# A change to a kernel

A Trainium2 kernel in raw Bass. Each change is traced through the code before it is run; then its result is given, and at the end why.

## The inputs

From the reference program:

~~~python
D_MODEL = 1024
BATCH = 1
SEQ = 256
DEPTH = 2
HEAD_DIM = 64
MOBA_HEADS = 8
SB_HEADS = 8
MOBA_WIDTH = MOBA_HEADS * HEAD_DIM
SB_WIDTH = SB_HEADS * HEAD_DIM
ATTN_IN = 3 * (MOBA_WIDTH + SB_WIDTH)
ATTN_OUT = MOBA_WIDTH + SB_WIDTH
MOBA_BLOCK = 256
MOBA_TOPK = 3
MOBA_Q_CHUNK = 32
SB_Q_BLOCK = 128
ROPE_THETA = 500000.0
ROPE_DIMS = HEAD_DIM // 4
GDN_HEADS = 8
GDN_HEAD_DIM = 128
GDN_WIDTH = GDN_HEADS * GDN_HEAD_DIM
GDN_IN = 4 * GDN_WIDTH + 2 * GDN_HEADS
GDN_CONV = 4
GDN_CHUNK = 64
FFN_HIDDEN = -(-8 * D_MODEL // (3 * 256)) * 256
N_EVEN = (DEPTH + 1) // 2
N_ODD = DEPTH // 2
EPS = 1e-6
CTX_LEN = 256
GRID_W = 64
D_FF = 2816
N_MOD = 9
D_MIX = 1024
F_GROUPS = 4
F_GROUP_DIM = 64
F_W = F_GROUPS * F_GROUP_DIM
CONV_HEADS = 4
CONV_HEAD_DIM = 64
CONV_W = CONV_HEADS * CONV_HEAD_DIM
CONV_K = 3
MLA_HEADS = 8
QK_NOPE = 64
QK_ROPE = 32
V_DIM = 64
Q_LORA = 384
KV_LORA = 256
MLA_OUT = MLA_HEADS * V_DIM
ROPE_BASE = 10000.0
AXIS_ROPE = QK_ROPE // 2
Q_BLOCK = 128
def setup_inputs(seed=0):
    out = dict(first_inputs(seed))
    for name, value in second_inputs(seed + 1).items():
        if name != "x":
            out[name + "_2"] = value
    return out
def setup_inputs(seed=0):
    import zlib
    import numpy as np
    out = dict(_drawn_inputs(seed))
    spreads = {}
    factors = {'norm_mix_g': 2.749,
     'gdn_norm_g': 4.95,
     'ctx_2': 3.817,
     'ffn1_norm_2': 8.0,
     'mix_norm_2': 5.676,
     'q_norm_2': 38.927,
     'kv_norm_2': 41.057,
     'ffn2_norm_2': 42.153,
     'final_norm_2': 8.129}
    for name, (base, spread) in spreads.items():
        noise = np.random.default_rng([zlib.crc32(name.encode()), seed]).standard_normal(out[name].shape)
        drawn = base * np.exp(spread * noise) if base else spread * noise
        out[name] = jnp.asarray(drawn.astype(out[name].dtype))
    for name, factor in factors.items():
        out[name] = (out[name] * factor).astype(out[name].dtype)
    return out
~~~

## The kernel

This version passes the check below. Parts that the changes do not touch are left out, as marked.

~~~python
from contextlib import ExitStack
import numpy as np
import concourse.bass as bass
from concourse import mybir
F32 = mybir.dt.float32
F32R = mybir.dt.float32r
I32 = mybir.dt.int32
ACT = mybir.ActivationFunctionType
ALU = mybir.AluOpType
AX_X = mybir.AxisListType.X
P = 128
D = 1024
KD = D // P
T = 256
NT = T // P
FFN = 2816
EPS = 1e-6
NEG = -1e30
HEADS = 8
# ... lines 20 to 22 left out
MLA_QK = 96
MLA_SCALE = float(MLA_QK) ** -0.5
F_DIM = 64
ROPE_THETA = 500000.0
MOD1, MOD2 = 6, 9
# ... lines 28 to 33 stand in the diff
def constants():
    p = np.arange(P)[:, None]
    f = np.arange(P)[None, :]
# ... lines 37 to 42 stand in the diff
        b = 1 << n
        c[f"merge{n}"] = ((p // b) % 2 == 0) * (f // b == p // b + 1) * 1.0
    late = np.where(f <= p, 0.0, NEG)
    c["causal"] = np.concatenate([late, np.zeros((P, P)), late], 1)
    strict = (p < f) * 1.0
    valid = np.concatenate([strict, np.ones((P, P)), strict], 1)
    c["valid"] = valid
    c["invalid"] = np.where(valid > 0, 0.0, NEG)
    swap = np.zeros((P, P))
    inv = np.zeros((P, 1))
    half = DH // 8
    freq = (np.float32(ROPE_THETA) ** (-np.arange(half, dtype=np.float32) * np.float32(2.0) / np.float32(2 * half))).astype(np.float32)
# ... lines 55 to 66 left out
    for axis, where in ((0, t // 64), (1, t % 64)):
        for d in range(8):
            a, b = 64 + 16 * axis + d, 64 + 16 * axis + 8 + d
            ang = (where.astype(np.float32) * inv2[d]).astype(np.float32)
            swap2[b, a] = -1.0
            swap2[a, b] = 1.0
            cos[a] = cos[b] = np.cos(ang)
            sin[a] = sin[b] = np.sin(ang)
# ... lines 75 to 77 left out
    w = 2 * np.pi * (np.outer(np.arange(F_DIM), np.arange(F_DIM)) % F_DIM) / F_DIM
    norm = 1.0 / np.sqrt(F_DIM * T)
    z = np.zeros((F_DIM, F_DIM))
    cd, sd = np.cos(w) * norm, np.sin(w) * norm
    c["dft_d"] = np.concatenate([np.block([[cd, z], [z, cd]]), np.block([[sd, z], [z, sd]])], 1)
# ... lines 83 to 90 stand in the diff
        cols.append(a)
    table = np.ascontiguousarray(np.concatenate(cols, 1).astype(np.float32))
    return table, at
VECTOR_TILES = (
# ... lines 95 to 99 left out
def vector_columns():
    at = {}
    for n, rows in enumerate(VECTOR_TILES):
        col = n * P
# ... lines 104 to 107 left out
class Linear:
# ... lines 109 to 117 left out
            return self.loads[j]
        if b is None:
            b, j = j // BODY, j % BODY
        return [(0, b * self.stride + self.offsets[j], P)]
# ... lines 122 to 128 stand in the diff
            st.append(Linear("swiglu", (w_in, layer), KD, 2 * nf, tokens, offsets=cols, stride=2 * P, ada=hosts[2 * n]))
            st.append(Linear("residual", (w_out, layer), nf, KD, tokens, row0=f0 * P, source="a", gate=norm,
                             last=n == len(FFN_PARTS) - 1, first=n == 0, ada=hosts[2 * n + 1]))
    m1, m2 = "first", "second"
    st += [("norm", "mod", ("mix", 0), T),
           Linear("project", ("attn_w_in", 0), KD, 24, T, ada=(m1, 4, 6)),
           ("attention",),
           Linear("residual", ("attn_w_out", 0), KD, KD, T, source="h", gate=("mix", 0), last=True, first=True, ada=(m1, 10, 2)),
# ... lines 137 to 233 left out
def build(nc, dram, out, stages):
    tiles = number(stages)
    table, const_at = constants()
    vec_at = vector_columns()
    with ExitStack() as stack:
        def sb(name, shape, dt=F32):
            return stack.enter_context(nc.sbuf_tensor(name, shape, dt))
        def sem(name):
            return stack.enter_context(nc.semaphore(name))
# ... lines 243 to 249 left out
        ada_raw = sb("ada_raw", [P, 2, 2, HALF])
        ada_acc = sb("ada_acc", [P, 2, HALF])
        mod1 = sb("mod1", [P, 2 * MOD1 * KD])
        mod2 = sb("mod2", [P, 2, 2 * MOD2 * KD])
        consts = sb("consts", [P, table.shape[1]])
        vec = sb("vec", [P, 4 * P])
        cond = sb("cond", [P, 3 * KD])
        coef = sb("coef", [P, 2, 4, KD])
        ssq = sb("ssq", [P, 2 * T])
        sq = sb("sq", [P, 2, 2 * T])
        rstd = sb("rstd", [P, 2 * T])
        tmp = sb("tmp", [P, 4, T])
        heads_c = sb("heads_c", [P, 2, HEADS])
        base = nc.sbuf_base
        limit = nc.sbuf_usable_end
        def at(name, kib, shape, dt=F32):
            offset = (base + 63) // 64 * 64 + int(kib * 1024)
            size = int(np.prod(shape[1:])) * 4
            assert offset + size <= limit, (name, offset + size - limit)
            return nc.alloc_sbuf_tensor_at(name, shape, dt, offset=offset)
        a_hi = at("a_hi", 0, [P, KD, 2 * T], F32R)
        a_lo = at("a_lo", 16, [P, KD, 2 * T], F32R)
        silu_g = at("silu_g", 32, [P, 2, 2 * T])
        a_f = at("a_f", 36, [P, 2, 2 * T])
        x_in = at("x_in", 0, [P, 2, D])
        ctx_in = at("ctx_in", 8, [P, 2, D])
# ... lines 276 to 281 stand in the diff
        v_tok = at("v_tok", 33, [P, NT, D])
        sc = at("sc", 41, [P, 2, 3 * P])
        scn = at("scn", 44, [P, 2, 3 * P])
        pr = at("pr", 47, [P, 2, 3 * P])
# ... lines 286 to 289 left out
        gates = at("gates", 35, [P, 8, 2, HEADS])
# ... lines 291 to 315 left out
        qh = at("qh", 0, [P, HEADS, 2 * T])
        kv = at("kv", 48, [P, HEADS, 2 * T])
        v_tok2 = at("v_tok2", 16, [P, 4, HEADS * DH])
        rot2 = at("rot2", 24, [P, 2, T])
        p2 = at("p2", 28, [P, 2, 2, 2 * T])
        pt2 = at("pt2", 36, [P, 2, 4, T])
        stat2 = at("stat2", 44, [P, 16, 8])
        ps = stack.enter_context(nc.psum_tensor("ps", [P, 8, 2 * T], F32))
        def const(name, k=None):
# ... lines 325 to 331 stand in the diff
        s_cond = sem("conditions_ready")
        s_xT = sem("input_block_transposed")
        s_xcopy = sem("input_block_copied")
        s_ang = sem("angles_ready")
        s_rope = sem("rope_tables_ready")
        s_raw = [sem(f"raw_tile_loaded_{k}") for k in range(RING)]
        s_hi = sem("tile_hi_written")
        s_lo = sem("tile_lo_written")
        s_tile = sem("tile_multiplied")
        s_evac = sem("tile_result_taken")
        s_ada_in = [sem(f"modulation_rows_loaded_{k}") for k in range(2)]
        s_ada_use = sem("modulation_rows_used")
        s_ada_T = sem("modulation_sums_transposed")
        s_mod = sem("modulation_columns_written")
        s_silu = sem("silu_done")
        s_ahi = sem("hidden_hi_written")
        s_alo = sem("hidden_lo_written")
        s_sq = sem("residual_squared")
        s_ssq = sem("square_sums_ready")
        s_ssT = sem("square_sums_over_partitions")
        s_rstd = sem("rstd_ready")
        s_nt = sem("normed_block_ready")
        s_nhi = sem("normed_block_hi_written")
        s_h = sem("h_block_written")
        s_conv = sem("conv_tap_added")
        s_outT = sem("output_block_transposed")
        s_outc = sem("output_copied")
        s_out = sem("output_stored")
        act_chain, dve_chain, pool_chain = sem("scalar_step"), sem("vector_step"), sem("gpsimd_step")
        done = {}
        def event(name):
            if name not in done:
                done[name] = sem(name)
            return done[name]
# ... lines 366 to 378 left out
        def over_bodies(eng, lin, turns, emit, first=0):
# ... lines 380 to 416 left out
        def attention_tensor(pe, st):
            mm, tr = nc.tensor.matmul, nc.tensor.transpose
            pe.wait_ge(s_evac, tiles_before(st))
            pe.wait_ge(s_mod, units_before(st))
            pe.wait_ge(s_rope, 2)
            for j in range(4):
                mm(ps[:, j, :], const("swap"), blk(2 * j, 2), start=True, stop=True).then_inc(event("rotated"), 1)
# ... lines 424 to 478 left out
        def attention_scalar(act, st):
            for m in range(4):
                act.wait_ge(event("values_turned"), m + 1)
                dst = v_tok[:, :, 2 * m * P:(2 * m + 2) * P].rearrange("p t (i n) -> p i t n", i=2)
                nc.scalar.copy(dst, ps[:, 4 + m, :].rearrange("p (i t n) -> p i t n", i=2, t=NT)).then_inc(event("v_tok_written"), 1)
            def exps(u):
# ... lines 485 to 490 left out
                else:
                    link(act, nc.scalar.activation(p, s, ACT.Abs), "act")
                    link(act, nc.scalar.activation(p, p, ACT.Exp, scale=-1.0), "act")
                    nc.scalar.activation(p, p, ACT.Ln, bias=1.0).then_inc(event("exps"), 1)
            def out_weights(u):
                if u < 8:
                    act.wait_ge(event("middle"), u + 1)
                    nc.scalar.copy(pt[:, u % 2], ps[:, 2 + u % 2, 0:3 * P]).then_inc(event("weights_out"), 1)
# ... lines 499 to 501 left out
            for i in range(18):
# ... lines 503 to 506 left out
                if i >= 3 and i % 2:
                    b = (i - 3) // 2
                    act.wait_ge(event("pair_attended"), b + 1)
                    nc.scalar.copy(h_hi[:, b, 0:T], ps[:, 4 + b % 2, 0:T]).then_inc(event("att_hi"), 1)
        def attention_vector(dve, st):
            V = nc.vector
            for j in range(8):
# ... lines 514 to 516 left out
                V.tensor_tensor(blk(j), blk(j), rot[:, j % 2], ALU.add).then_inc(event("roped"), 1)
# ... lines 518 to 529 left out
            def probabilities(u):
# ... lines 531 to 536 left out
                else:
                    link(dve, V.scalar_tensor_tensor(out=p, in0=s, scalar=0.0, in1=p, op0=ALU.max, op1=ALU.add), "dve")
                    V.tensor_tensor(p, p, const("valid"), ALU.mult).then_inc(event("probs"), 1)
# ... lines 540 to 554 left out
        def attention_gpsimd(pool, st):
            pool.wait_ge(s_rope, 2)
            for j in range(8):
                pool.wait_ge(event("rotated"), j // 2 + 1)
                nc.gpsimd.tensor_tensor(blk(j), blk(j), rope[:, 0, :], ALU.mult).then_inc(event("rope_cos_part"), 1)
            for u in range(8, 16):
# ... lines 561 to 563 left out
                nc.gpsimd.tensor_tensor(scn[:, u % 2], sc[:, u % 2], const("invalid"), ALU.add).then_inc(event("sb_masked"), 1)
# ... lines 565 to 568 left out
        def delta_tensor(pe, st):
            mm, tr = nc.tensor.matmul, nc.tensor.transpose
# ... lines 571 to 575 left out
            for j in range(8):
# ... lines 577 to 579 left out
                mm(ps[:, 2 + j % 2, :], ones, sq[:, j % 2], start=True, stop=True).then_inc(event("qk_sums"), 1)
# ... lines 581 to 664 left out
        def delta_scalar(act, st):
            A = nc.scalar.activation
            act.wait_ge(s_silu, delta_silus(st))
            act.wait_ge(event("ab_copied"), 1)
            A(gates[:, 3], gates[:, 1], ACT.Sigmoid).then_inc(event("beta_ready"), 1)
# ... lines 670 to 672 left out
            A(gates[:, 2], gates[:, 2], ACT.Ln, bias=1.0).then_inc(event("gate_logs"), 1)
            for j in range(8):
                if j >= 2:
                    act.wait_ge(event("qk_sums"), j - 1)
                A(sq[:, j % 2], blk(2 * j, 2), ACT.Square).then_inc(event("qk_squared"), 1)
# ... lines 678 to 680 left out
            for j in range(8):
                act.wait_ge(event("qk_logs"), j + 1)
                A(qk_r[:, j], qk_r[:, j], ACT.Exp, scale=-0.5).then_inc(event("qk_rstd"), 1)
            act.wait_ge(event("g_cumulated"), 1)
            A(gates[:, 2], gates[:, 1], ACT.Exp)
            A(gates[:, 4], gates[:, 0], ACT.Exp).then_inc(event("gate_exps"), 1)
            for G in range(2):
                for gr in (2 * G, 2 * G + 1):
                    act.wait_ge(event("decay_logs"), gr + 1)
                    A(q_g[:, gr % 2], ps[:, 0, :].rearrange("p (i c n) -> p i c n", i=2, c=2)[:, :, 1, :], ACT.Exp)
                    A(d_e[:], d_c[:], ACT.Exp).then_inc(event("decays"), 1)
                for level in range(7):
                    for s in range(2):
# ... lines 694 to 697 left out
                        nc.scalar.copy(inv_t[:, s], ps[:, s, :].rearrange("p (m n) -> p m n", m=4)).then_inc(event("merge_bx_copied"), 1)
                for gr in (2 * G, 2 * G + 1):
                    act.wait_ge(event("delta_out"), gr + 1)
                    A(o_sq[:], ps[:, 4, :], ACT.Square).then_inc(event("delta_squared"), 1)
                    act.wait_ge(event("delta_sums"), gr + 1)
                    link(act, A(o_r[:], ps[:, 5, :], ACT.Ln, scale=1.0 / GD, bias=const("eps")), "act")
                    A(o_r[:], o_r[:], ACT.Exp, scale=-0.5).then_inc(event("delta_rstd"), 1)
                    act.wait_ge(event("delta_gated"), gr + 1)
                    nc.scalar.copy(h_hi[:, 2 * gr:2 * gr + 2, 0:T], o_sq[:].rearrange("p (b n) -> p b n", b=2)).then_inc(event("delta_hi"), 1)
        def qk_log(act, j):
            act.wait_ge(event("qk_sums"), j + 1)
            nc.scalar.activation(qk_r[:, j], ps[:, 2 + j % 2, :], ACT.Ln, bias=const("eps")).then_inc(event("qk_logs"), 1)
# ... lines 710 to 739 left out
                    V.tensor_scalar(d_a[:, m], const("upto"), gates[:, 6, c, h:h + 1], None, ALU.mult)
# ... lines 741 to 749 left out
                link(dve, V.tensor_tensor(d_e[:], d_e[:], spread(const("upto"), 4), ALU.mult), "dve")
# ... lines 751 to 807 left out
        def delta_gpsimd(pool, st):
            for G in range(2):
                for level in range(7):
                    for s in range(2):
# ... lines 812 to 815 left out
                        nc.gpsimd.tensor_tensor(inv_m[:, s], inv_l[:, s], spread(const(f"merge{level}"), 4), ALU.mult).then_inc(event("merge_masked"), 1)
        def mixer_base(st):
            return 0 if st[1] == 0 else 1
        def mixer_tensor(pe, st):
# ... lines 820 to 836 left out
            for i, tokens in ((0, 2 * T), (1, n_s * T)):
                pe.wait_ge(event("latents_squared"), nb + i + 1)
                mm(ps[:, 4 + i, 0:tokens], ones, sq[:, i, 0:tokens], start=True, stop=True).then_inc(event("latent_sums"), 1)
            mm(ps[:, 6, 0:T], const("swap2"), proj2[:, 13, 0:T], start=True, stop=True).then_inc(event("k_rotated"), 1)
# ... lines 841 to 851 left out
        def mixer_scalar(act, st):
# ... lines 853 to 855 left out
            def fourier_out(i):
                f, c = i % 2, i // 2
                act.wait_ge(event("fourier_done"), b + i + 1)
                nc.scalar.copy(h_hi[:, f, cols(c)], ps[:, 2 + i % 2, 0:T]).then_inc(event("mixed_hi"), 1)
            for i in range(2 * n_s):
# ... lines 861 to 863 left out
                nc.scalar.copy(fm[:, i % 2], ps[:, i % 2, :].rearrange("p (t n) -> p t n", t=NT)).then_inc(event("fourier_copied"), 1)
# ... lines 865 to 867 left out
            for i, (tokens, width) in enumerate(((2 * T, 256), (n_s * T, 384))):
                act.wait_ge(event("latent_sums"), nb + i + 1)
                link(act, nc.scalar.activation(rstd[:, 0:tokens], ps[:, 4 + i, 0:tokens], ACT.Ln, scale=1.0 / width, bias=const("eps")), "act")
                nc.scalar.activation(rstd[:, 0:tokens], rstd[:, 0:tokens], ACT.Exp, scale=-0.5).then_inc(event("latent_rstd"), 1)
                lb = lat_base(st)
                for k, (blk_, dst, c) in enumerate(latent_parts(n_s)[i]):
                    n = lb + (0 if i == 0 else 4) + k
                    act.wait_ge(event("latent_scaled"), n + 1)
                    nc.scalar.copy(lat_hi[:, dst, cols(c)], tmp[:, n % 4]).then_inc(event("latent_hi"), 1)
            for f in range(2):
                act.wait_ge(event("conv_mixed"), nb + f + 1)
                nc.scalar.copy(h_hi[:, 2 + f, 0:n_s * T], cv[:, f, 0:n_s * T]).then_inc(event("conv_hi"), 1)
# ... lines 880 to 948 left out
        def mla_tensor(pe, st):
            mm, tr = nc.tensor.matmul, nc.tensor.transpose
            units, b0, L = mla_units(st), mla_base(st), mixer_base(st)
            pe.wait_ge(s_evac, tiles_before(st))
            for h in range(HEADS):
                if h >= 4:
                    pe.wait_ge(event("q_roped"), 8 * L + h - 3)
                mm(ps[:, h % 4, 0:T], const("swap2")[0:MLA_QK], qh[0:MLA_QK, h, 0:T], start=True, stop=True).then_inc(event("q_rotated"), 1)
# ... lines 957 to 1002 left out
        def mla_scalar(act, st):
            units, b0, L = mla_units(st), mla_base(st), mixer_base(st)
            for h in range(HEADS):
                act.wait_ge(event("v2_turned"), 8 * L + h + 1)
                v = ps[:, 4 + h % 2, :].rearrange("p (t n) -> p t n", t=4)[:, :, DH:P]
                nc.scalar.copy(v_tok2[:, :, h * DH:(h + 1) * DH], v).then_inc(event("v_tok2_written"), 1)
                nc.scalar.copy(kv[DH:MLA_QK, h, :], proj2[DH:MLA_QK, 13, :]).then_inc(event("keys_whole"), 1)
            n = len(units)
            def exps(i):
                _, _, _, nk = units[i]
                act.wait_ge(event("mla_max"), b0 + i + 1)
                for t in range(NT):
                    last = nc.scalar.activation(p2[:, i % 2, t, 0:nk], ps[:, 2 * (i % 2) + t, 0:nk], ACT.Exp, scale=MLA_SCALE,
                                                bias=stat2[:, i, 2 + t:3 + t], accum_out=stat2[:, i, 4 + t:5 + t])
                last.then_inc(event("mla_exps"), 1)
            for i in range(n + 2):
                if i < n:
                    exps(i)
                if 1 <= i < n + 1:
                    nk = units[i - 1][3]
                    act.wait_ge(event("mla_turned"), b0 + i)
                    nc.scalar.copy(pt2[:, (i - 1) % 2, 0:nk // P, 0:P], ps[:, 4, 0:nk].rearrange("p (k n) -> p k n", n=P)).then_inc(event("mla_copied_act"), 1)
                if i >= 3 and i % 2:
                    b = (i - 3) // 2
                    act.wait_ge(event("mla_pair"), b0 // 2 + b + 1)
                    nc.scalar.copy(h_hi[:, 4 + b % 4, cols(b // 4)], ps[:, 6 + b % 2, 0:T]).then_inc(event("mla_hi"), 1)
        def mla_vector(dve, st):
            V = nc.vector
            units, b0, L = mla_units(st), mla_base(st), mixer_base(st)
            for h in range(HEADS):
# ... lines 1033 to 1037 left out
                V.tensor_tensor(q, q, rot2[r, h % 2], ALU.add).then_inc(event("q_roped"), 1)
# ... lines 1039 to 1067 left out
        def lat_blocks(lin):
            i = next(n for n, s in enumerate(stages) if s is lin)
            total = 0
            for s in stages[:i]:
                if not isinstance(s, Linear) and s[0] == "mixer":
                    total += 4 + 3 * (1 if s[1] else 2)
            return total
# ... lines 1075 to 1086 stand in the diff
                r = 0
                for name, k in rows:
                    src = {"b_mod_2": lambda: dram["b_mod_2"][0:1], "b_mod_2'": lambda: dram["b_mod_2"][1:2]}.get(name, lambda: dram[name])()
                    rank = len(src.shape)
                    letters = "abc"[:rank]
                    flat = src.rearrange(" ".join(letters) + " -> (" + " ".join(letters) + ")") if rank > 1 else src
# ... lines 1093 to 1098 stand in the diff
                slot = first % RING
                if not (isinstance(g, int) and g < RING):
                    sp.wait_ge(s_lo, g - RING + 1)
                rows = w_rows(lin)
                dst = raw[:, slot, 0:lin.kt * P].rearrange("p (k n) -> p k n", k=lin.kt)
                for to, col, n in lin.pieces(j, b):
                    src = rows[:, :, bass.ds(col, n)]
                    sp.dma_start(dst[:, :, to:to + n], src).then_inc(s_raw[slot], 16)
            def unit_pair(ada, k, u):
                which, first, unit0 = ada
# ... lines 1109 to 1123 stand in the diff
                    continue
                hosted = st.ada[2] if st.ada else 0
                ada = (st.ada[0], st.ada[1], st.unit0) if st.ada else None
                for j in range(BODY if st.loads is None else st.n):
# ... lines 1128 to 1132 left out
                if st.loads is None:
                    with_unit = min(hosted + 1, st.bodies)
                    over_bodies(sp, st, with_unit, lambda b: [(load(st, k, b), unit_pair(ada, k, b + (st.unit0 - 1))) for k in range(BODY)], 1)
                    over_bodies(sp, st, st.bodies, lambda b: [load(st, k, b) for k in range(BODY)], max(with_unit, 1))
# ... lines 1137 to 1140 left out
            if any(not isinstance(s, Linear) and s[0] == "norm" and s[1] == "final" for s in stages):
                sp.wait_ge(s_outc, 2)
            sp.dma_start(out[0].rearrange("(t p) d -> p t d", p=P), y_out[:]).then_inc(s_out, 16)
            sp.wait_ge(s_out, 16)
        @block.gpsimd
        def _(pool):
# ... lines 1147 to 1152 stand in the diff
                    delta_gpsimd(pool, st)
        @block.tensor
        def _(pe):
            mm, tr = nc.tensor.matmul, nc.tensor.transpose
            def tile(lin, j, b, h_waits):
# ... lines 1158 to 1161 left out
                src = lin.more.get("source", "h")
                s0 = lin.more.get("source0", 0)
                hi, lo = {"h": (h_hi, h_lo), "a": (a_hi, a_lo), "lat": (lat_hi, lat_lo)}[src]
# ... lines 1165 to 1174 left out
            def unit_sums(lin_ada, unit0, b):
                dual = lin_ada[0] == "second"
                pe.wait_ge(s_ada_use, KD * (unit0 + b + 1))
# ... lines 1178 to 1183 left out
            def waits(lin):
                src = lin.more.get("source", "h")
                if src == "a":
                    return lambda k: (s_alo, lin.a0 - lin.kt + k + 1)
                if src == "lat":
                    total = lat_blocks(lin)
# ... lines 1190 to 1218 left out
                else:
                    for j in range(lin.n):
                        tile(lin, j, None, w if j == 0 else None)
            for st in stages:
# ... lines 1223 to 1232 stand in the diff
                        for t in range(2):
                            tr(ps[:, 1 + k % 4, t * P:(t + 1) * P], x_in[:, t, k * P:(k + 1) * P], ident)
                            last = tr(ps[:, 1 + k % 4, T + t * P:T + (t + 1) * P], ctx_in[:, t, k * P:(k + 1) * P], ident)
                        last.then_inc(s_xT, 1)
                    pe.wait_ge(s_vec, 1)
                elif st[0] == "modulation":
                    for b in range(st[3]):
                        unit_sums((st[1],), 0, b)
                elif st[0] == "norm":
                    at_ = st[4]
                    pe.wait_ge(s_ssq, at_["ssq"])
                    mm(ps[:, NORM_BANK, 0:st[3]], ones, ssq[:, 0:st[3]], start=True, stop=True).then_inc(s_ssT, 1)
                    if st[1] == "final":
                        for k in range(KD):
# ... lines 1247 to 1249 left out
                            for t in range(2):
                                last = tr(ps[:, 2 * (k // 4) + t, (k % 4) * P:(k % 4 + 1) * P], x[:, k, t * P:(t + 1) * P], ident)
# ... lines 1252 to 1299 left out
        def _(act):
            A = nc.scalar.activation
            def split(lin, j, b):
# ... lines 1303 to 1307 left out
                nc.scalar.copy(w_hi[:, slot, 0:n], raw[:, slot, 0:n]).then_inc(s_hi, 1)
            def epilogue(lin, j, b):
# ... lines 1310 to 1312 left out
                if lin.kind == "swiglu":
                    if j % 2 == 0:
                        act.wait_ge(s_tile, g + 1)
                        A(silu_g[:, (j // 2) % 2, 0:n], ps[:, slot, 0:n], ACT.Silu).then_inc(s_silu, 1)
                    else:
                        act.wait_ge(s_evac, g + 1)
                        blk_ = j // 2 if b is None else 2 * b + j // 2
                        dst = a_hi[:, blk_, 0:n] if isinstance(blk_, int) else \
                            a_hi[:].rearrange("p k n -> p (k n)")[:, bass.ds(b * (4 * T) + (j // 2) * 2 * T, n)]
                        nc.scalar.copy(dst, a_f[:, (j // 2) % 2, 0:n]).then_inc(s_ahi, 1)
                elif lin.kind in ("delta_in", "delta_gate"):
# ... lines 1324 to 1326 left out
                    dst = proj[:, t0 * T:(t0 + 1) * T] if b is None else proj[:, bass.ds(b * (BODY * T) + t0 * T, T)]
                    f = ACT.Silu if t0 < 32 else ACT.Copy
                    A(dst, y_conv[:, j % 2], f).then_inc(s_silu, 1)
                elif lin.kind == "residual" and lin.more["last"]:
                    act.wait_ge(s_evac, g + 1)
                    A(sq[:, j % 2, 0:n], x[:, j, 0:n], ACT.Square).then_inc(s_sq, 1)
            for st in stages:
# ... lines 1334 to 1351 stand in the diff
                    mode, which, tokens, a0 = st[1:]
                    act.wait_ge(s_ssT, a0["n"] + 1)
                    link(act, A(rstd[:, 0:tokens], ps[:, NORM_BANK, 0:tokens], ACT.Ln, scale=1.0 / D, bias=const("eps")), "act")
                    A(rstd[:, 0:tokens], rstd[:, 0:tokens], ACT.Exp, scale=-0.5).then_inc(s_rstd, 1)
                    if mode == "mod":
                        i = a0["subs"]
                        for k in range(KD):
                            for c in streams(tokens):
                                act.wait_ge(s_nt, i + 1)
                                A(h_hi[:, k, cols(c)], tmp[:, i % 4], ACT.Identity, bias=coef[:, c, 1, k:k + 1]).then_inc(s_nhi, 1)
                                i += 1
                    if mode == "replace":
                        for k in range(KD):
# ... lines 1365 to 1367 left out
                            A(sq[:, k % 2, 0:T], x[:, k, 0:T], ACT.Square).then_inc(s_sq, 1)
# ... lines 1369 to 1377 left out
        def _(dve):
# ... lines 1379 to 1383 left out
                V.tensor_tensor(w_lo[:, slot, 0:n], raw[:, slot, 0:n], w_hi[:, slot, 0:n].bitcast(F32), ALU.subtract).then_inc(s_lo, 1)
            def mod_columns(which, c, u, n, b=None):
                t = mod1[:] if which == "first" else mod2[:, c]
                return t[:, 4 * u:4 * u + n] if b is None else t[:, bass.ds(b * 4 + 4 * u, n)]
# ... lines 1388 to 1394 stand in the diff
                    row = 2 * k + i
                    for c in range(2 if dual else 1):
                        col = (c + 1 if dual else 0) * KD + row
# ... lines 1398 to 1407 stand in the diff
                dve.wait_ge(s_ada_T, u_run + b + 1)
                for c in range(2 if dual else 1):
                    dst = mod_columns(which, c, first, 4, b)
                    last = V.tensor_reduce(dst, ps[:, ADA_A + c, :].rearrange("p (q n) -> p q n", q=4), AX_X, ALU.add)
                last.then_inc(s_mod, 1)
            def after_body(lin, k, b):
                hosted = lin.ada[2] if lin.ada else 0
                known = isinstance(b, int)
# ... lines 1416 to 1436 left out
            def epilogue(lin, j, b):
# ... lines 1438 to 1457 left out
                elif kind in ("delta_in", "delta_gate"):
# ... lines 1459 to 1467 left out
                    for d in range(4):
                        col = c0 + 24 * (3 - d) + j
# ... lines 1470 to 1482 left out
                elif kind == "mixer_in":
                    V.tensor_copy(proj2[:, lin.more["first"] + j, 0:n], bank).then_inc(s_evac, 1)
# ... lines 1485 to 1488 left out
            def squares(lin, k):
                n = lin.tokens
                dve.wait_ge(s_sq, lin.sq0 + k + 1)
                add_squares(k, n)
            def add_squares(k, n):
# ... lines 1494 to 1497 left out
                if k == KD - 1:
                    last.then_inc(s_ssq, 1)
                else:
                    link(dve, last, "dve")
            def gates_of(lin):
# ... lines 1503 to 1505 left out
                for c in streams(lin.tokens):
                    m, bias = modulation(stack_, layer, i + 2, c)
# ... lines 1508 to 1513 left out
            def modulation(stack_, layer, i, c):
# ... lines 1515 to 1519 left out
            for st in stages:
                if isinstance(st, Linear):
                    if st.kind == "residual":
                        if st.more["first"]:
# ... lines 1524 to 1528 left out
                                    squares(lin, j - 1)
                            steps_of(dve, st, AHEAD, epi, split, after_body, last_of_body)
                            squares(st, KD - 1)
                            continue
# ... lines 1533 to 1539 stand in the diff
                    link(dve, V.tensor_scalar(ang[:, 1, :], ang[:, 0, :], 1.0 / (2 * np.pi), magic, ALU.mult, ALU.add), "dve")
                    link(dve, V.tensor_scalar(ang[:, 1, :], ang[:, 1, :], magic, None, ALU.subtract), "dve")
                    c1 = 6.28125
                    c2 = float(np.float32(np.round((2 * np.pi - c1) * 2 ** 19) / 2 ** 19))
                    c3 = float(np.float32(2 * np.pi - c1 - c2))
                    for cc_ in (c1, c2, c3):
                        link(dve, V.scalar_tensor_tensor(out=ang[:, 0, :], in0=ang[:, 1, :], scalar=-cc_, in1=ang[:, 0, :], op0=ALU.mult, op1=ALU.add), "dve")
# ... lines 1547 to 1574 stand in the diff
                    mode, which, tokens, a0 = st[1:]
                    if mode == "mod":
                        name, layer = which
                        stack_, gain, i, _ = NORMS[name]
                        dve.wait_ge(s_mod, units_before(st))
                        for c in streams(tokens):
                            m, bias = modulation(stack_, layer, i + 1, c)
                            V.tensor_tensor(coef[:, c, 3], m, bias, ALU.add)
                            m, bias = modulation(stack_, layer, i, c)
                            link(dve, V.tensor_tensor(coef[:, c, 1], m, bias, ALU.add), "dve")
                            g = vec_at[gain] + KD * layer
                            link(dve, V.scalar_tensor_tensor(out=coef[:, c, 0], in0=coef[:, c, 3], scalar=1.0, in1=vec[:, g:g + KD],
                                                             op0=ALU.add, op1=ALU.mult), "dve")
                    dve.wait_ge(s_rstd, a0["n"] + 1)
                    if mode == "mod":
                        parts = [(k, c) for k in range(KD) for c in streams(tokens)]
                        i0 = a0["subs"]
                        def lo(m):
                            k, c = parts[m]
                            dve.wait_ge(s_nhi, i0 + m + 1)
                            V.scalar_tensor_tensor(out=h_lo[:, k, cols(c)], in0=tmp[:, (i0 + m) % 4], scalar=coef[:, c, 1, k:k + 1],
                                                   in1=h_hi[:, k, cols(c)].bitcast(F32), op0=ALU.add, op1=ALU.subtract).then_inc(s_h, 1)
# ... lines 1597 to 1605 left out
                    elif mode == "replace":
                        g = vec_at["final_norm_g"]
                        def add(k):
                            dve.wait_ge(s_sq, a0["sq"] + k + 1)
# ... lines 1610 to 1613 left out
                            if k == KD - 1:
                                last.then_inc(s_ssq, 1)
# ... lines 1616 to 1647 left out
def kernel(**inputs):
# ... lines 1649 to 1653 left out
    dram = {name: nc.dram_tensor(f"in_{name}", list(a.shape), mybir.dt.from_np(a.dtype), kind="ExternalInput").ap()
# ... lines 1655 to 1659 left out
~~~

## The check

Each version is built for the chip and then run in the instruction-level simulator with its race detector on. The run must end, and the outputs must be finite and agree with the reference within bounds. A version can fail by a data race, a semaphore race, a deadlock, NaN or inf, wrong values, a read of memory that it has not written, or a refusal by the build. The simulator fills memory that was never written with NaN and refuses most reads of bytes that still belong to an earlier tile. The race detector takes semaphore waits and drains, with what follows from them, as order. Queue order serves between TensorE's matmuls and transposes, except in the row-tile case below; on another engine it does not order a compute instruction's write after an earlier compute instruction's read, whatever the distance. It also counts as data races, when nothing orders them, two engines on one PSUM bank and 32-partition quadrant, reads included; two matmuls from different row tiles of one tiling mode into one bank and quadrant; and two Pool instructions in which different Q7 cores both read or both write the same 16 partitions, the cores being counted from each operand's start partition. A wait on an engine's compute instruction covers its earlier compute instructions. Most reads of SBUF or PSUM bytes last written under another tensor's name are refused, padding included.

## Change 1, to the kernel above

~~~diff
--- before.py
+++ after.py
@@ -28,6 +28,8 @@
 RING = 4
 AHEAD = 3
 BODY = 4
+FIRST_UNITS = 4
+FIRST = 8
 HALF = 512
 ADA_A, ADA_B, NORM_BANK = 4, 5, 7
 FFN_PARTS = ((0, 8), (8, 8), (16, 6))
@@ -37,6 +39,8 @@
     c = {}
     c["ident"] = (p == f) * 1.0
     c["ones"] = np.ones((P, P))
+    c["eps"] = np.full((P, 1), EPS)
+    c["half_pi"] = np.full((P, 1), np.pi / 2)
     c["upto"] = (p <= f) * 1.0
     c["from"] = (p >= f) * 1.0
     for n in range(7):
@@ -83,8 +87,6 @@
     w = 2 * np.pi * (np.outer(np.arange(T), np.arange(T)) % T) / T
     c["dft_cos"] = np.concatenate([np.cos(w)[:P], np.cos(w)[P:]], 1)
     c["dft_sin"] = np.concatenate([-np.sin(w)[:P], -np.sin(w)[P:]], 1)
-    c["eps"] = np.full((P, 1), EPS)
-    c["half_pi"] = np.full((P, 1), np.pi / 2)
     at, cols = {}, []
     for name, a in c.items():
         at[name] = (sum(x.shape[1] for x in cols), a.shape[1])
@@ -122,7 +124,7 @@
     def columns(self, j):
         return P if self.loads is None else max(a + n for a, _, n in self.loads[j])
 def plan():
-    st = [("setup",), ("modulation", "first", 0, 4)]
+    st = [("setup",), ("modulation", "first", 0, FIRST_UNITS)]
     def ffn(w_in, w_out, layer, tokens, norm, hosts):
         for n, (f0, nf) in enumerate(FFN_PARTS):
             cols = [f0 * P, FFN + f0 * P, (f0 + 1) * P, FFN + (f0 + 1) * P]
@@ -276,6 +278,7 @@
         vec_in = at("vec_in", 16, [P, 4, P])
         pos_i = at("pos_i", 18, [P, T], I32)
         ang = at("ang", 19, [P, 3, T])
+        ada_first = at("ada_first", 22, [P, FIRST, 2, HALF])
         y_out = at("y_out", 0, [P, 2, D])
         proj = at("proj", 0, [P, 33 * T])
         rope = at("rope", 60, [P, 2, T])
@@ -325,7 +328,10 @@
             a, n = const_at[name]
             return consts[:, a:a + n] if k is None else consts[:, a + k * T:a + (k + 1) * T]
         ident, ones = const("ident"), const("ones")
-        s_in = sem("inputs_loaded")
+        s_in = sem("vectors_and_unit_matrices_loaded")
+        s_xin = sem("streams_loaded")
+        s_rest = sem("tables_loaded")
+        s_first = [sem(f"first_modulation_rows_loaded_{k}") for k in range(FIRST)]
         s_vecT = sem("vectors_transposed")
         s_vec = sem("vector_columns_ready")
         s_zero = sem("vector_rows_cleared")
@@ -1075,12 +1081,8 @@
         block = stack.enter_context(nc.Block())
         @block.sync
         def _(sp):
-            sp.dma_start(consts[:], dram["constants"]).then_inc(s_in, 16)
-            sp.dma_start(x_in[:], dram["x"][0].rearrange("(t p) d -> p t d", p=P)).then_inc(s_in, 16)
-            sp.dma_start(ctx_in[:], dram["ctx_2"][0].rearrange("(t p) d -> p t d", p=P)).then_inc(s_in, 16)
-            sp.dma_start(pos_i[:], dram["positions"].to_broadcast([P, T])).then_inc(s_in, 16)
-            sp.dma_start(heads_c[:, 0, :], dram["gdn_a_log"].to_broadcast([P, HEADS])).then_inc(s_in, 16)
-            sp.dma_start(heads_c[:, 1, :], dram["gdn_dt_bias"].to_broadcast([P, HEADS])).then_inc(s_in, 16)
+            head = const_at["upto"][0]
+            sp.dma_start(consts[:, 0:head], dram["constants"][:, 0:head]).then_inc(s_in, 16)
             sp.wait_ge(s_zero, 1)
             n = 0
             for t, rows in enumerate(VECTOR_TILES):
@@ -1093,6 +1095,13 @@
                     sp.dma_start(vec_in[r:r + k, t, :], flat.rearrange("(r q) -> r q", q=P)).then_inc(s_in, 16)
                     r += k
                     n += 1
+            sp.dma_start(x_in[:], dram["x"][0].rearrange("(t p) d -> p t d", p=P)).then_inc(s_xin, 16)
+            sp.dma_start(ctx_in[:], dram["ctx_2"][0].rearrange("(t p) d -> p t d", p=P)).then_inc(s_xin, 16)
+            def load_tables():
+                sp.dma_start(consts[:, head:], dram["constants"][:, head:]).then_inc(s_rest, 16)
+                sp.dma_start(pos_i[:], dram["positions"].to_broadcast([P, T])).then_inc(s_rest, 16)
+                sp.dma_start(heads_c[:, 0, :], dram["gdn_a_log"].to_broadcast([P, HEADS])).then_inc(s_rest, 16)
+                sp.dma_start(heads_c[:, 1, :], dram["gdn_dt_bias"].to_broadcast([P, HEADS])).then_inc(s_rest, 16)
             def load(lin, j, b):
                 g = lin.g0 + (j if b is None else BODY * b + j)
                 first = lin.g0 + j
@@ -1109,15 +1118,23 @@
                 name, per = ("ada_w", 2 * MOD1) if which == "first" else ("w_mod_2", 2 * MOD2)
                 layer, column = first // per, first % per - unit0
                 w = dram[name][layer].rearrange("(k p) n -> p k n", p=P)
-                if k >= 2 or not (isinstance(u, int) and u == 0):
-                    sp.wait_ge(s_ada_use, KD * u + 2 * (k - 1))
-                sp.dma_start(ada_raw[:, k % 2], w[:, 2 * k:2 * k + 2, bass.ds((u + column) * HALF, HALF)]).then_inc(s_ada_in[k % 2], 16)
+                src = w[:, 2 * k:2 * k + 2, bass.ds((u + column) * HALF, HALF)]
+                if isinstance(u, int) and u < FIRST_UNITS:
+                    i = KD // 2 * u + k
+                    if i >= FIRST:
+                        sp.wait_ge(s_ada_use, 2 * (i - FIRST + 1))
+                    sp.dma_start(ada_first[:, i % FIRST], src).then_inc(s_first[i % FIRST], 16)
+                    return
+                sp.wait_ge(s_ada_use, KD * u + 2 * (k - 1))
+                sp.dma_start(ada_raw[:, k % 2], src).then_inc(s_ada_in[k % 2], 16)
             pending = None
             for st in stages:
                 if not isinstance(st, Linear) and st[0] == "modulation":
                     for u in range(st[3]):
                         for k in range(KD // 2):
                             unit_pair((st[1], st[2], 0), k, u)
+                        if u == 2:
+                            load_tables()
                         if u < len(tiles) and u < BODY:
                             load(*tiles[u], None)
                 if not isinstance(st, Linear):
@@ -1147,6 +1164,15 @@
             for st in stages:
                 if isinstance(st, Linear):
                     pass
+                elif st[0] == "setup":
+                    for k in range(KD):
+                        pool.wait_ge(s_sq, k + 1)
+                        if k:
+                            pool.wait_ge(event("input_squares_added"), k)
+                            last = nc.gpsimd.tensor_tensor(ssq[:], ssq[:], sq[:, k % 2, :], ALU.add)
+                        else:
+                            last = nc.gpsimd.tensor_copy(ssq[:], sq[:, 0, :])
+                        last.then_inc(event("input_squares_added"), 1) if k < KD - 1 else last.then_inc(s_ssq, 1)
                 elif st[0] == "attention":
                     attention_gpsimd(pool, st)
                 elif st[0] == "delta":
@@ -1223,10 +1249,11 @@
                 if isinstance(st, Linear):
                     linear(st)
                 elif st[0] == "setup":
-                    pe.wait_ge(s_in, 16 * (6 + sum(len(r) for r in VECTOR_TILES)))
+                    pe.wait_ge(s_in, 16 * (1 + sum(len(r) for r in VECTOR_TILES)))
                     for t in range(4):
                         last = tr(ps[:, 0, t * P:(t + 1) * P], vec_in[:, t, :], ident)
                     last.then_inc(s_vecT, 1)
+                    pe.wait_ge(s_xin, 32)
                     for k in range(KD):
                         if k >= 4:
                             pe.wait_ge(s_xcopy, k - 3)
@@ -1334,18 +1361,20 @@
                 if isinstance(st, Linear):
                     steps_of(act, st, AHEAD + 1, epilogue, split, lambda *a: None)
                 elif st[0] == "setup":
-                    act.wait_ge(s_in, 16 * (6 + sum(len(r) for r in VECTOR_TILES)))
-                    act.wait_ge(s_ang, 1)
-                    A(rope[:, 1, :], ang[:, 0, :], ACT.Sin).then_inc(s_rope, 1)
-                    A(rope[:, 0, :], ang[:, 1, :], ACT.Sin, scale=-1.0, bias=const("half_pi")).then_inc(s_rope, 1)
                     act.wait_ge(s_vec, 1)
+                    act.wait_ge(s_in, 16 * (1 + sum(len(r) for r in VECTOR_TILES)))
                     c0 = vec_at["c"]
                     A(cond[:], vec[:, c0:c0 + 3 * KD], ACT.Silu).then_inc(s_cond, 1)
                     for k in range(KD):
+                        act.wait_ge(s_xT, k + 1)
+                        nc.scalar.copy(x[:, k, :], ps[:, 1 + k % 4, :]).then_inc(s_xcopy, 1)
                         act.wait_ge(s_xcopy, k + 1)
                         if k >= 2:
                             act.wait_ge(event("input_squares_added"), k - 1)
                         A(sq[:, k % 2, :], x[:, k, :], ACT.Square).then_inc(s_sq, 1)
+                    act.wait_ge(s_ang, 1)
+                    A(rope[:, 1, :], ang[:, 0, :], ACT.Sin).then_inc(s_rope, 1)
+                    A(rope[:, 0, :], ang[:, 1, :], ACT.Sin, scale=-1.0, bias=const("half_pi")).then_inc(s_rope, 1)
                     for g in range(min(AHEAD + 1, len(tiles))):
                         split(*tile_of(g), None)
                 elif st[0] == "norm":
@@ -1388,7 +1417,13 @@
             def ada_rows(which, k, u_run, b):
                 dual = which == "second"
                 total = u_run + b
-                dve.wait_ge(s_ada_in[k % 2], total * 32 + (k // 2 + 1) * 16)
+                if isinstance(total, int) and total < FIRST_UNITS:
+                    n = KD // 2 * total + k
+                    rows = ada_first[:, n % FIRST]
+                    dve.wait_ge(s_first[n % FIRST], 16 * (n // FIRST + 1))
+                else:
+                    rows = ada_raw[:, k % 2]
+                    dve.wait_ge(s_ada_in[k % 2], (total - FIRST_UNITS) * 32 + (k // 2 + 1) * 16)
                 if k == 0 and not (isinstance(total, int) and total == 0):
                     dve.wait_ge(s_mod, total)
                 for i in range(2):
@@ -1398,10 +1433,10 @@
                         if row:
                             if c == 0:
                                 dve.wait_ge(s_ada_use, total * KD + row)
-                            last = V.scalar_tensor_tensor(out=ada_acc[:, c], in0=ada_raw[:, k % 2, i], scalar=cond[:, col:col + 1],
+                            last = V.scalar_tensor_tensor(out=ada_acc[:, c], in0=rows[:, i], scalar=cond[:, col:col + 1],
                                                           in1=ada_acc[:, c], op0=ALU.mult, op1=ALU.add)
                         else:
-                            last = V.tensor_scalar(ada_acc[:, c], ada_raw[:, k % 2, i], cond[:, col:col + 1], None, ALU.mult)
+                            last = V.tensor_scalar(ada_acc[:, c], rows[:, i], cond[:, col:col + 1], None, ALU.mult)
                     last.then_inc(s_ada_use, 1)
             def ada_sum(which, first, u_run, b):
                 dual = which == "second"
@@ -1533,7 +1568,15 @@
                     steps_of(dve, st, AHEAD, epilogue, split, after_body, last_of_body)
                 elif st[0] == "setup":
                     V.memset(vec_in[:], 0.0).then_inc(s_zero, 1)
-                    dve.wait_ge(s_in, 16 * (6 + sum(len(r) for r in VECTOR_TILES)))
+                    dve.wait_ge(s_vecT, 1)
+                    V.tensor_copy(vec[:], ps[:, 0, :]).then_inc(s_vec, 1)
+                    dve.wait_ge(s_cond, 1)
+                elif st[0] == "modulation":
+                    for b in range(st[3]):
+                        for k in range(4):
+                            ada_rows(st[1], k, 0, b)
+                        ada_sum(st[1], st[2], 0, b)
+                    dve.wait_ge(s_rest, 64)
                     link(dve, V.tensor_copy(ang[:, 2, :], pos_i[:]), "dve")
                     link(dve, V.tensor_scalar(ang[:, 0, :], ang[:, 2, :], const("freq"), None, ALU.mult), "dve")
                     magic = 12582912.0
@@ -1547,28 +1590,6 @@
                     link(dve, V.tensor_scalar(ang[:, 0, :], ang[:, 0, :], 3.1415925, -3.1415925, ALU.min, ALU.max), "dve")
                     link(dve, V.tensor_scalar(ang[:, 2, :], ang[:, 0, :], -1.0, None, ALU.mult), "dve")
                     V.tensor_tensor(ang[:, 1, :], ang[:, 0, :], ang[:, 2, :], ALU.max).then_inc(s_ang, 1)
-                    dve.wait_ge(s_vecT, 1)
-                    V.tensor_copy(vec[:], ps[:, 0, :]).then_inc(s_vec, 1)
-                    for k in range(KD):
-                        dve.wait_ge(s_xT, k + 1)
-                        V.tensor_copy(x[:, k, :], ps[:, 1 + k % 4, :]).then_inc(s_xcopy, 1)
-                    dve.wait_ge(s_cond, 1)
-                    for k in range(KD):
-                        dve.wait_ge(s_sq, k + 1)
-                        if k == 0:
-                            last = V.tensor_copy(ssq[:], sq[:, 0, :])
-                        else:
-                            last = V.tensor_tensor(ssq[:], ssq[:], sq[:, k % 2, :], ALU.add)
-                        if k == KD - 1:
-                            last.then_inc(s_ssq, 1)
-                        else:
-                            last.then_inc(event("input_squares_added"), 1)
-                            dve.wait_ge(event("input_squares_added"), k + 1)
-                elif st[0] == "modulation":
-                    for b in range(st[3]):
-                        for k in range(4):
-                            ada_rows(st[1], k, 0, b)
-                        ada_sum(st[1], st[2], 0, b)
                     for g in range(min(AHEAD, len(tiles))):
                         split(*tile_of(g), None)
                 elif st[0] == "norm":
~~~

### Trace

1. The hunks in the diff's order.
 - New FIRST_UNITS = 4 and FIRST = 8. The `eps` and `half_pi` columns move up in the table to stand before `upto`. `plan` uses FIRST_UNITS.
 - New SBUF buffer `ada_first` at 22 KiB, shape [P, 8, 2, 512].
 - `s_in` is split into `s_in`, `s_xin` and `s_rest`, and eight `s_first` are new.
 - The sync queue loads the head columns first, then the vectors, then x and ctx. `load_tables` comes at u == 2.
 - `unit_pair` and `ada_rows` use `ada_first` for units 0..3, and `ada_raw` counts from unit 4.
 - Pool gains the sums of squares into `ssq`.
 - PE waits for `s_in` and then `s_xin`.
 - ScalarE takes over the x copies from PSUM banks 1..4, and its rope Sins move after them.
 - VectorE loses the x copies and square sums. Its angle work moves after the modulation units.

2. Space of `ada_first`. It takes 8*2*512*4 = 32768 bytes, so 22 to 54 KiB. Alive beside it are x_in 0..8, ctx_in 8..16, vec_in 16..18, pos_i 18..19, ang 19..22 and rope 60..62 KiB. No overlap. `proj` covers 22..33 KiB later, after the units' reads have fed `s_mod`.

3. Table head. `ident` 128, `ones` 128, `eps` 1 and `half_pi` 1 give head = 258 columns. The sync queue sends one head DMA plus one per vector row group, which equals the wait `16 * (1 + sum(len(r) ...))` in both PE and ScalarE. `half_pi` and `eps` are therefore loaded before ScalarE uses them. `freq` lies past head, and VectorE waits `dve.wait_ge(s_rest, 64)`, four DMAs of 16, before reading it and `pos_i`. `swap` and `invalid` are read after `s_rope` reaches 2, which follows `s_ang` and so `s_rest`. Closed.

4. Is a slot of `ada_first` overwritten early? Pair i = 4u + k. For i = 0..7 there is no wait and every slot is fresh. For i = 8 the wait is `s_ada_use` >= 2, and pair 0 consumes rows 0 and 1, giving exactly 2. For i = 15 it is 16, pair 7's last row. The reader waits 16 on first use and 32 on second, on the slot's own semaphore, so two DMAs in flight never share a count. Slot order holds.

5. `ada_raw` from unit 4. Unit 4, k = 0 waits 30 and `ada_raw[0]` is fresh. For k = 2 it waits 34, which is rows 0 and 1 of unit 4. Unit 5, k = 0 waits 38, after unit 4's pair 2. The reader's count is (4 - 4)*32 + 16 = 16 for k = 0 and 32 for k = 2. The counts agree.

6. Pool sums. k = 0 waits `s_sq` 1 and copies. k = 1 waits `s_sq` 2 and its own event at 1. k = 7 waits 8 and 7 and increments `s_ssq`. All operands are SBUF and start at partition 0, so each Q7 core keeps to its own 16 partitions. ScalarE at k = 2 waits the event at 1 before rewriting sq[0], and at k = 7 waits 6. Later ScalarE writes of `sq` follow `s_ssT`, which follows `s_ssq`. Ordered.

7. Can the new order deadlock? ScalarE waits `s_vec`, which VectorE gives after `s_vecT`, which PE gives before any x work. ScalarE's `s_xT` comes from PE after `s_xin`, which needs no compute beyond `s_zero`. PE at k = 4..7 waits `s_xcopy` 1..4, from ScalarE. `s_ang` comes after VectorE's four units, which wait on PE's `s_ada_T`. PE reaches those after `s_vec` and the x transposes, and neither needs `s_ang`. `load_tables` at u == 2 stands after waits up to `s_ada_use` 8, from unit 0. No cycle.

8. The PSUM banks of the x copies. PE puts block k into bank 1 + k % 4: k = 3 and k = 7 land in bank 4. ADA_A is also 4. Unit 0's sums are read from it by `ps[:, ADA_A + c, :]` in `ada_sum`, and only the transposes announced by `s_ada_T` can have put them there. What orders the bank's change of use?

9. In the removed code VectorE did all eight x copies and, next in its queue, the modulation rows. PE's `pe.wait_ge(s_ada_use, KD * (unit0 + b + 1))`, value 8 for unit 0, therefore covered the copy of k = 7. Now ScalarE does `nc.scalar.copy(x[:, k, :], ps[:, 1 + k % 4, :])`, and VectorE goes on after only `dve.wait_ge(s_cond, 1)`. That increment comes from the Silu, which stands before ScalarE's first x copy.

10. Other edges, tried one by one. PE's transposes wait `s_xcopy` up to 7 - 3 = 4, which covers copies k = 0..3 and so the first use of bank 4, but not k = 7. `s_vec` is VectorE's copy of bank 0. `ada_rows` of unit 0 waits on `s_first` DMAs, which have no wait for i = 0..7, and on `s_ada_use`, its own count. `s_mod` is skipped at total 0. The rest of `unit_sums` is left out, but the old code needed no `s_xcopy` there, and the diff does not add one.

11. Timing does not separate them for certain either. ScalarE's k = 7 copy follows seven copies and seven Squares, with Squares from k = 2 on held for Pool's sums. VectorE needs only eight row steps of 512 elements, with the first rows queued right after x. So PE can write bank 4 while ScalarE has yet to read block 7 or is reading it, and VectorE's `tensor_reduce` of bank 4 has no order against that read either. The PSUM page of the Trainium skill says that two engines on one bank and quadrant are not arbitrated: a collision raises an error and the read returns wrong data.

12. Remaining places. The angle chain keeps its links, and `s_ang` is given before the Sins. ScalarE's Square waits `s_xcopy` for its own copy. `ang` is rewritten under `proj` only after project tiles that depend on ScalarE's splits, which come later than its Sins. These hold.

13. Weighing. Buffers, counts and waits for the new loads hold. The unordered pair is ScalarE's read of bank 4 for k = 7 against PE's unit 0 transposes into bank 4 (and VectorE's read of it). The missing edge exists on every schedule, so the detector should report it before any value is compared. A residual doubt is the unprinted body of `unit_sums`. The forecast is a data race on a PSUM bank.

Verdict before the run: it fails with a data race (chance of passing: 6 in 100).

### Result

The version failed with a data race.

~~~text
PsumBankConflict: PSUM bank conflict (core 0): Activation READ(ps) and the earlier PE WRITE(ps) both use PSUM bank 4, partitions 0-31, and nothing orders them: the earlier instruction is PE instruction #40 and engine Activation is only synchronized with PE instructions through #36.
Prior Instruction I-2416 :  PE Matmult out=[dt.float32@ps_set+2432:[[4096, 128], [1, 128]]] in=[dt.float32@consts_set:[[4611, 128], [1, 128]], dt.float32@ada_acc_set+384:[[1024, 128], [1, 128]]] start_tensor_calc=True stop_tensor_calc=True is_transpose=True tile_size=(128, 128) tile_position=(0, 0)  update:S[modulation_sums_transposed]++1
Current Instruction I-14895 : ACT TensorCopy wait:S[input_block_transposed]>=8 out=[dt.float32@x_set+3584:[[4096, 128], [1, 512]]] in=[dt.float32@ps_set+2048:[[4096, 128], [1, 512]]]  update:S[input_block_copied]++1
~~~

## Trying a fix

Steps 8 to 11 found it. `x_set+3584` is block 7, `ps_set+2048` is bank 4. PE #36 ends 4 + 32 setup transposes; #40, with `ada_acc_set+384` into `ps_set+2432`, is unit 0's fourth. PE needs `s_xcopy` at `KD` before the modulation units; this also covers banks 1 to 3.

~~~diff
--- before.py
+++ after.py
@@ -1264,4 +1264,5 @@
                     pe.wait_ge(s_vec, 1)
                 elif st[0] == "modulation":
+                    pe.wait_ge(s_xcopy, KD)
                     for b in range(st[3]):
                         unit_sums((st[1],), 0, b)
~~~

ScalarE gives `s_xcopy` eight times, so the wait at `KD` puts all its bank reads before unit 0's transposes, and VectorE's reduction follows through `s_ada_T`. ScalarE's copies need only `s_xT`, earlier conditions and Pool's sums, none of which needs PE's modulation work, so no deadlock arises. No count or space changes. The main risk is a second fault hidden by the first, in the split loads or left-out lines; it looks small. Chance of passing: 85 in 100.

The patched version passed the check.

The run confirms that the added `pe.wait_ge(s_xcopy, KD)` closes the reported conflict and that no other fault stops the version in the simulator; the patched version was not run on a chip. The patch cures the fault and keeps the whole change. It gives up the overlap of unit 0's transposes with ScalarE's last copies. VectorE could take the same wait beside `dve.wait_ge(s_cond, 1)`, which would hold back its row steps too.

## Why change 1 failed

In the kernel before the change, VectorE copied all eight blocks before the modulation rows, so `pe.wait_ge(s_ada_use, KD * (unit0 + b + 1))` also covered the last copy.

The rule is in the Trainium skill's PSUM page: the hardware neither arbitrates nor stalls, and colliding reads return wrong data with an error raised. Transposes landing first would also overwrite block 7. On a chip the values could be wrong whenever the accesses meet (not run).

The trace in hindsight. Steps 8 to 10 decided it: bank 4's double use, the VectorE order that was lost, and the reach of the `s_xcopy` waits. Step 9 is loose in one point: in the removed code VectorE's wait on `s_cond` and its sums into `ssq` stood between the copies and the modulation rows; the copies still came first, so its conclusion stands.

Step 10 rested in part on the left-out body of `unit_sums`, where a wait could have stood; the result settles that none there ordered the pair. The further pair in step 11, VectorE's read of bank 4, is not named by the message. The patched version orders it too, through `s_ada_T`.

To carry over. When a PSUM evacuation moves to another engine, list the later users of each bank, and check which of their waits covered the copy only because the old engine's queue put it first.
